# A change to a kernel

A Trainium2 kernel in raw Bass. Each change is traced through the code before it is run; then its result is given, and at the end why.

## The inputs

From the reference program:

~~~python
D_MODEL = 1024
BATCH = 1
SEQ = 256
DEPTH = 1
CHUNK = 64
GMLP_BLOCK = 128
GMLP_GROUPS = 4
GMLP_WIDTH = D_MODEL
GMLP_GROUP_DIM = GMLP_WIDTH // GMLP_GROUPS
SB_HEADS = 16
SB_HEAD_DIM = 64
SB_WIDTH = SB_HEADS * SB_HEAD_DIM
SB_QBLOCK = 128
D_FF = 2816
N_BRANCHES = 2
D_IN = 2 * GMLP_WIDTH + 3 * SB_WIDTH + N_BRANCHES * D_MODEL
EPS = 1e-6
DEPTH_2 = 2
N_MIXERS = 4
HEAD_DIM = 128
GLA_HEADS = 4
GLA_DK = D_MODEL // 2 // GLA_HEADS
GLA_DV = D_MODEL // GLA_HEADS
GLA_GATE_RANK = 16
GLA_GATE_NORMALIZER = 16.0
GLA_COLS = (GLA_HEADS * GLA_DK, GLA_HEADS * GLA_DK, GLA_HEADS * GLA_DV, GLA_HEADS * GLA_DV, GLA_GATE_RANK)
MOBA_HEADS = D_MODEL // HEAD_DIM
MOBA_BLOCK = 256
MOBA_TOPK = 3
MOBA_QCHUNK = 16
MOBA_COLS = (D_MODEL, D_MODEL, D_MODEL)
ROPE_THETA = 500000.0
ROPE_DIM = HEAD_DIM // 4
NEG_INF = -1e30
GDN_HEADS = D_MODEL // HEAD_DIM
GDN_DK = HEAD_DIM
GDN_WIDTH = GDN_HEADS * GDN_DK
GDN_CONV = 4
HGRN_HEADS = 8
HGRN_F_DIM = 128
def setup_inputs(seed=0):
    out = dict(first_inputs(seed))
    for name, value in second_inputs(seed + 1).items():
        if name != "x":
            out[name + "_2"] = value
    return out
def setup_inputs(seed=0):
    import zlib
    import numpy as np
    out = dict(_drawn_inputs(seed))
    spreads = {}
    factors = {'b_gate': 5.086,
     'gmlp_ln_g': 4.105,
     'gmlp_ln_b': 3.698,
     'ff2_norm': 2.933,
     'gla_b_gk_2': 8.0,
     'gla_norm_g_2': 8.0}
    for name, (base, spread) in spreads.items():
        noise = np.random.default_rng([zlib.crc32(name.encode()), seed]).standard_normal(out[name].shape)
        drawn = base * np.exp(spread * noise) if base else spread * noise
        out[name] = __import__('jax').numpy.asarray(drawn.astype(out[name].dtype))
    for name, factor in factors.items():
        out[name] = (out[name] * factor).astype(out[name].dtype)
    return out
~~~

## The kernel

This version passes the check below. Parts that the changes do not touch are left out, as marked.

~~~python
from contextlib import ExitStack
import numpy as np
import concourse.bass as bass
from concourse import mybir
F32 = mybir.dt.float32
FR = mybir.dt.float32r
I32 = mybir.dt.int32
ALU = mybir.AluOpType
ACT = mybir.ActivationFunctionType
AX = mybir.AxisListType.X
P = 128
D = 1024
# ... lines 13 to 42 left out
def build(nc, x, ff1_norm, ff1_w_gate, ff1_w_up, ff1_w_down, mix_norm, w_in, b_gate, gmlp_ln_g, gmlp_ln_b,
# ... lines 44 to 47 left out
    with ctx:
        sems = {}
        def S(name):
            if name not in sems:
                sems[name] = ctx.enter_context(nc.semaphore("s_" + name))
            return sems[name]
# ... lines 54 to 65 left out
        neg = sb("neg", [P, 384])
# ... lines 67 to 69 left out
        ps = ctx.enter_context(nc.psum_tensor("ps", [P, 8, 512], F32))
# ... lines 71 to 90 left out
        with ExitStack() as phase:
            Q, K, V, U, VG = [sb(n, [P, 2, D], F32, phase) for n in ("Q", "K", "V", "U", "VG")]
            YAH, YAL, YBH, YBL = [sb(n, [P, 8, 256], FR, phase) for n in ("YAH", "YAL", "YBH", "YBL")]
# ... lines 94 to 96 left out
            Z = sb("Z", [P, 2, 768], F32, phase)
# ... lines 98 to 260 left out
        def reach(n):
            j = max(n + 1, 0)
            while j < len(chunks) and freed[j] <= n:
# ... lines 264 to 276 left out
        for name, (b, at, end, width, kts) in blocks.items():
            mm0_count[name] = (max(mm0_count.values()) if mm0_count else 0) + (name != "low")
# ... lines 279 to 292 left out
        def aux_use(key, split, bank=None):
# ... lines 294 to 364 left out
        def filled(key):
            return S("filled"), aux_table[key][1]
        def emptied(key):
            sem, count = aux_table[key][3]
            return S(sem), count
# ... lines 370 to 415 left out
        def pe_last_fill(key, ins):
            pe_seen["fills"] += 1
            assert aux_table[key][1] == pe_seen["fills"], key
            ins.then_inc(S("filled"), 1)
# ... lines 420 to 437 left out
        def wait_parts(key_of):
            def wait(e, part, t, kt):
                if kt % 4 == 0:
                    if part == "h":
                        e.wait_ge(*high(key_of(t, kt // 4)))
                    else:
                        e.wait_ge(*emptied(key_of(t, kt // 4)))
# ... lines 445 to 511 left out
        def pe_seven(e, f, s, j):
# ... lines 513 to 524 left out
            if first and f in SCALED_FFNS:
                e.wait_ge(*emptied(("rsb", f)))
                e.wait_ge(*((S("x_low"), 2) if f == "f1" else (S("yl"), 8)))
            elif first and f == "f3":
                e.wait_ge(S("og"), 8)
            elif first:
                e.wait_ge(*emptied(("mz", 7)))
# ... lines 532 to 636 left out
        def pe_mixer(e):
# ... lines 638 to 646 left out
            def mix(half):
                for t in range(2):
                    key = ("mix", t, half)
                    pe_wait_free(e, key)
                    e.wait_ge(*emptied("ws"))
# ... lines 652 to 657 left out
            def turn_ya(half):
                for t in range(2):
                    e.wait_ge(*emptied(("mix", t, half)))
                    pe_turn(e, ("ya", t, half), [U[:, t, half * 512 + i * P:half * 512 + (i + 1) * P]
                                                 for i in range(4)])
            run("u0")
            for half, name in ((0, "u1"), (1, "q0")):
                for now in pe_gemm(e, name, XTH, XTL):
                    if now == (0, 1):
                        mix(half)
                    elif now == (0, 3):
                        turn_ya(half)
                done.add(name)
            run("k0")
            yb = set()
            def attention():
                def turn_pair(k):
                    half, sl = k // 4, slice(k * P, k * P + P)
                    for tag in ("q", "k"):
                        for t in range(2):
                            e.wait_ge(*ev(f"{tag}{half}", t))
                    pe_turn(e, ("qk", k), [Q[:, 0, sl], Q[:, 1, sl], K[:, 0, sl], K[:, 1, sl]])
                def sums(k):
                    first, second = ps[:, 6, :].rearrange("p (a n) -> p a n", a=2), ps[:, 7, 256:512]
                    if k == 0:
# ... lines 683 to 689 stand in the diff
                        e.matmul(first, trir[:, :], part[:, :, 0:256], start=i == 0, stop=False)
                    for i, part in enumerate(high_low):
                        e.matmul(first[:, :, P:256], onesr[:, :], part[:, :, 256:384], start=False, stop=i == 1)
                    for i, part in enumerate(high_low):
                        ins = e.matmul(second.rearrange("p (a n) -> p a n", a=2), trir[:, :], part[:, :, 256:384],
                                       start=i == 0, stop=i == 1)
                    ins.then_inc(S("cum"), 1)
                def scores(k):
                    key, m = ("z", k), k % 2
                    pe_wait_free(e, key)
                    e.wait_ge(*emptied(("qk", k)))
                    for keys, queries in ((slice(256, 384), slice(0, 256)), (slice(384, 512), slice(P, 256))):
                        n = queries.start
                        for i in range(2):
                            r = slice(64 * i, 64 * i + 64)
                            o = ps[:, 4 + i, 0:256] if n == 0 else ps[:, 4 + i, 256:384]
                            ins = e.matmul(o, QK[r, m, keys], QK[r, m, queries], start=True, stop=True)
                    pe_last_fill(key, ins)
                def values(k):
                    if k % 4 == 0:
# ... lines 710 to 715 stand in the diff
                            y = ps[64 * i:64 * i + 64, 7, P * t:256]
                            z = Z[:, k % 2, 384 * i + 256 * t:384 * i + 256 + P * t]
                            ins = e.matmul(y, V[:, t, 64 * h:64 * h + 64], z, start=t == 0, stop=t == 1)
                    ins.then_inc(S("y"), 1)
                turn_pair(0)
                yield
                for k in range(8 + 1):
                    if "gb1" in done and "squash" not in done:
                        done.add("squash")
                        for _ in range(2):
                            yield
                    if k > 0:
# ... lines 728 to 744 stand in the diff
                run(name, side=side)
            wait_ya = wait_parts(lambda t, half: ("ya", t, half))
            for name in ("wa0", "wa1"):
                run(name, YAH, YAL, wait_ya if name == "wa0" else None, side=side)
            def wait_yb(e, part, t, kt):
                if t == 0:
                    e.wait_ge(S("yh" if part == "h" else "yl"), kt + 1)
            def turn_m(half, both=(0, 1)):
                for t in both:
                    e.wait_ge(S("mrg"), 2 * half + t + 1)
                    pe_turn(e, ("m", t, half), [GB[:, t, half * 512 + i * P:half * 512 + (i + 1) * P]
                                                for i in range(4)])
            for now in pe_gemm(e, "wb0", YBH, YBL, wait_yb):
                if now is None:
                    advance(side)
                else:
                    while not {2 * now[1], 2 * now[1] + 1} <= yb:
                        advance(side)
            while side:
                advance(side)
            for now in pe_gemm(e, "wb1", YBH, YBL, None, 4):
                if now == (0, 3):
                    turn_m(0)
            for now in pe_gemm(e, "wo0", YAH, YAL, wait_parts(lambda t, half: ("m", t, half)), 4):
                if now in ((0, 1), (0, 2)):
# ... lines 770 to 774 left out
        def pe_gla(e):
# ... lines 776 to 793 left out
            def gates():
# ... lines 795 to 816 left out
                def head_out(h):
# ... lines 818 to 823 left out
                    e.wait_ge(*emptied(("st", h)))
# ... lines 825 to 828 left out
                for h in range(5):
                    if h < 4:
                        while ("gk1", "gv1")[h // 2] not in done:
# ... lines 832 to 839 left out
                    if h == 2 or h == 4:
                        while f"gg{h // 2 - 1}" not in done:
# ... lines 842 to 852 left out
            while side:
# ... lines 854 to 859 left out
        def pe_moba(e):
            done, pt, ot = set(), set(), set()
            def heads():
# ... lines 863 to 868 left out
                for i in range(8 + 1):
                    if i < 8:
                        m, key = i % 2, ("mz", i)
                        pe_wait_free(e, key)
                        e.wait_ge(*emptied(("mqk", i)))
# ... lines 874 to 883 left out
                    if i + 1 < 8:
                        while f"mk{(i + 1) // 4}" not in done:
# ... lines 886 to 891 left out
            def values():
                for h0 in range(0, 8, 2):
                    while h0 + 1 not in pt or f"mv{h0 // 4}" not in done:
                        yield
                    b = 7
                    if h0 % 4 == 0:
                        for t in range(2):
                            e.wait_ge(*ev(f"mv{h0 // 4}", t))
                    if h0 >= 2:
                        e.wait_ge(S("vl"), h0 // 2)
                    for h in range(h0, h0 + 2):
                        e.wait_ge(*emptied(("mpt", h)))
                        o = ps[:, b, 256 * (h - h0):256 * (h - h0) + 256]
                        e.matmul(o, MV[:, 0, h * P:(h + 1) * P], PT[:, h, 0:256], start=True, stop=False)
                        ins = e.matmul(o[:, P:256], MV[:, 1, h * P:(h + 1) * P], PT[:, h, 256:384], start=False,
                                       stop=True)
                    ins.then_inc(S("mo"), 1)
                    ot.update((h0, h0 + 1))
                    yield
# ... lines 911 to 918 left out
            for name in ("mq1", "mk1", "mv0", "mv1"):
                pe_plain(e, name, XTH, XTL, side=side)
                done.add(name)
                if name == "mv0":
                    side.append(values())
            for now in pe_gemm(e, "mo0", OTH, OTL, wait_ot):
                if now is None:
                    advance(side)
                else:
                    while not {2 * now[1], 2 * now[1] + 1} <= ot:
# ... lines 929 to 932 left out
            while side:
# ... lines 934 to 953 left out
        def act_program(e):
# ... lines 955 to 959 left out
            def high_to(last):
                while at_chunk["next"] <= min(last, len(chunks) - 1):
# ... lines 962 to 966 left out
                    e.activation(wh_of(j)[:, 0:m], source(j), ACT.Copy).then_inc(S("wh"), 1)
                    at_chunk["next"] += 1
            def more():
                high_to(lead(at_chunk["step"] - 1))
# ... lines 971 to 996 left out
            def split(key, dst, src):
                e.wait_ge(*filled(key))
                e.activation(dst, src, ACT.Copy).then_inc(high(key)[0], 1)
            def high_x(key, k):
                return e.activation(XTH[:, k, rows(key[2])], turned_piece(key, k), ACT.Copy, scale=gcol[:, k:k + 1])
            def split_x(stage, t, half):
                key = ("x", stage, t, half)
                if stage == 1:
                    e.wait_ge(*filled(key))
# ... lines 1006 to 1026 left out
            def ffn(f, stage, halves, rs_stage, side):
# ... lines 1028 to 1066 left out
                def copy_part(name, t, dst):
                    e.wait_ge(*product(name, t))
                    e.activation(dst, ps[:, bank_of(name, t), 256:512], ACT.Copy).then_inc(S("part"), 1)
                def high_h(i):
                    e.wait_ge(S("hsum"), len(NARROW) * FFNS.index(f) + i + 1)
                    e.activation(HH[:, 4 + 2 * i:6 + 2 * i, :].rearrange("p a n -> p (a n)"), HB[:, 2 + i % 2, :],
                                 ACT.Copy).then_inc(S("hh"), 1)
                def high_sums(s):
                    e.wait_ge(S("ssum"), PAIRS * FFNS.index(f) + s + 1)
                    e.activation(sums_of(f, s)[0], SG[:, SEVEN[f][s] % 2, :], ACT.Copy).then_inc(S("sh"), 1)
                for t in block(f"{f}g0", 4):
# ... lines 1078 to 1080 left out
                    if t == 0:
                        while left:
# ... lines 1083 to 1098 left out
                for t in block(f"{f}d0", 0, MORE):
                    if t is None:
# ... lines 1101 to 1105 left out
                        if at_chunk["step"] == last_seven(f):
                            e.wait_ge(S("used"), last_seven(f) + 1)
                            e.activation(SG[:, 0, :], ps[:, SEVEN_BANKS[0], :], ACT.Copy).then_inc(S("taken"), 1)
# ... lines 1109 to 1132 left out
            def mixer():
                done = set()
                def plain(name, dst, half, side):
                    for t in block(name):
                        if t is None:
                            advance(side)
                        elif t == 0:
                            e.wait_ge(*product(name, t))
                            e.activation(dst[:, t, cols(half)], ps[:, bank_of(name, t), :], ACT.Copy,
# ... lines 1142 to 1163 left out
                for t in block("u0"):
                    if t is not None:
                        if t == 0:
                            e.wait_ge(*emptied("ws"))
                        gelu("u0", U, 0, t)
                steps = 0
                for t in block("u1"):
                    if t is None:
                        if steps == 2:
                            split_ya(0)
                        steps += 1
                    else:
                        gelu("u1", U, 1, t)
                steps = 0
                for t in block("q0"):
                    if t is None:
                        if steps == 2:
                            split_ya(1)
                        steps += 1
                    elif t == 0:
                        e.wait_ge(*product("q0", 0))
                        e.activation(Q[:, 0, cols(0)], ps[:, bank_of("q0", 0), :], ACT.Copy,
                                     scale=rs[:, 0:1]).then_inc(ev("q0", 0)[0], 1)
                tables("natural_log_exp_and_others")
                plain("k0", K, 0, ())
                yb = set()
                def attention():
                    def copy_pair(k):
                        if k >= 2:
                            e.wait_ge(*filled(("z", k - 2)))
# ... lines 1194 to 1199 stand in the diff
                        if "gb1" in done and "squash" not in done:
                            done.add("squash")
                            tables("sigmoid_and_others")
                            for tag, dst in (("ga", GA), ("gb", GB)):
                                for t in range(2):
                                    for half in range(2):
                                        e.wait_ge(*ev(f"{tag}{half}", t))
                                    e.activation(dst[:, t, :], dst[:, t, :], ACT.Sigmoid).then_inc(
                                        S(f"gate_{tag}"), 1)
                            tables("natural_log_exp_and_others")
                            more()
                            for _ in range(2):
                                yield
                        if k > 0:
                            e.wait_ge(S("cumz"), k)
                            e.activation(Z[:, (k - 1) % 2, :], Z[:, (k - 1) % 2, :], ACT.Exp).then_inc(S("w"), 1)
                        more()
                        if k < 8:
                            if k > 0:
                                e.wait_ge(S("spl"), k)
                            e.wait_ge(*emptied(("z", k)))
                            a = own(e.activation(SP_, Z[:, k % 2, :], ACT.Abs))
                            e.wait_ge(S("act"), a)
                            a = own(e.activation(SP_, SP_, ACT.Exp, scale=-1.0))
                        yield
# ... lines 1225 to 1235 stand in the diff
                            e.wait_ge(S("spd"), k + 1)
# ... lines 1237 to 1246 stand in the diff
                side = [attention()]
                for name, dst, half in (("v0", V, 0), ("q1", Q, 1), ("k1", K, 1), ("v1", V, 1)):
                    plain(name, dst, half, side)
                for name in ("ga0", "ga1", "gb0", "gb1", "wa0", "wa1"):
                    no_readout(name, 0, side)
                    done.add(name)
                def split_m(half):
                    for t in range(2):
                        key = ("m", t, half)
                        split(key, YAH[:, hsl(half), rows(t)], aux4(key))
                b, at, end, width, kts = blocks["wb0"]
                for j in range(at, end):
                    high_to(lead(j - 2))
                    at_chunk["step"] = j
                    while not {2 * (j - at), 2 * (j - at) + 1} <= yb:
                        advance(side)
                    advance(side)
                while side:
                    advance(side)
                for t in block("wb1", 4):
                    if t == 0:
                        split_m(0)
                for t in block("wo0", 4):
                    if t == 0:
                        split_m(1)
                for t in block("wo1", 4):
# ... lines 1273 to 1281 left out
            def gla():
                done = set()
                def copy_first(name, dst, at):
                    e.wait_ge(*product(name, 0))
                    e.activation(dst[:, 0, at], ps[:, bank_of(name, 0), :], ACT.Copy).then_inc(ev(name, 0)[0], 1)
# ... lines 1287 to 1294 left out
                e.activation(wgkh[:, :], wgk[:, :], ACT.Copy).then_inc(S("wgkh"), 1)
                e.wait_ge(S("used"), blocks["low"][2])
                e.activation(lowTH[:, :], ps[0:16, bank_of("low", 0), 0:256], ACT.Copy).then_inc(S("lowh"), 1)
# ... lines 1298 to 1301 left out
                def gates():
                    for pair in range(2):
                        key = ("la", pair)
                        e.wait_ge(*emptied(key))
# ... lines 1306 to 1309 left out
                        a = own(e.activation(both, both, ACT.Exp, scale=-1.0))
# ... lines 1311 to 1313 left out
                    for pair in range(2):
# ... lines 1315 to 1317 left out
                        e.activation(LAT[:, two, :], E1[:, two, :], ACT.Exp, scale=1.0 / 16.0).then_inc(S("eg"), 1)
                        e.wait_ge(S("eg"), 4 * pair + 1)
                        e.activation(E1[:, two, :], E1[:, two, :], ACT.Exp, scale=-1.0 / 16.0).then_inc(S("eg"), 1)
                        e.activation(EC1[:, two, :], CUM[:, two, P:256], ACT.Exp, scale=1.0 / 16.0).then_inc(S("eg"), 1)
                        e.activation(EK0[:, two, :], EK0[:, two, :], ACT.Exp, scale=1.0 / 16.0).then_inc(S("eg"), 1)
# ... lines 1323 to 1331 left out
                    for h in range(5):
                        if h < 4:
                            while ("gk1", "gv1")[h // 2] not in done:
# ... lines 1335 to 1340 left out
                        if h == 2 or h == 4:
                            while f"gg{h // 2 - 1}" not in done:
# ... lines 1343 to 1345 left out
                for name in ("gq0", "gk0", "gq1", "gk1"):
                    for t in block(name):
                        if t is None:
                            advance(side)
                        else:
                            dst = QT if name[1] == "q" else KT
                            e.wait_ge(*product(name, t))
                            e.activation(dst[:, 2 * int(name[2]) + t, :], ps[:, bank_of(name, t), 256:512],
                                         ACT.Copy).then_inc(S("gpart"), 1)
# ... lines 1355 to 1372 left out
                while side:
# ... lines 1374 to 1381 left out
            def moba():
                done, pt, ot = set(), set(), set()
                parts = (slice(0, P), slice(P, 384))
                def copy_first(name, dst, half):
                    e.wait_ge(*product(name, 0))
                    e.activation(dst[:, 0, cols(half)], ps[:, bank_of(name, 0), :], ACT.Copy).then_inc(
                        ev(name, 0)[0], 1)
                def heads():
                    def copy_head(i):
                        if i >= 2:
                            e.wait_ge(*filled(("mz", i - 2)))
                        e.wait_ge(*filled(("mqk", i)))
                        e.activation(QKT[:, i % 2, :], ps[:, aux_bank(("mqk", i)), :], ACT.Copy).then_inc(
                            emptied(("mqk", i))[0], 1)
                    copy_head(0)
                    yield
                    for i in range(8 + 1):
                        more()
                        if i < 8:
                            e.wait_ge(S("mx"), i + 1)
                            for t, c in enumerate(parts):
                                e.activation(PR[:, i % 2, c], PR[:, i % 2, c], ACT.Exp, bias=mx[:, i, 2 + t:3 + t],
                                             accum_out=mx[:, i, 4 + t:5 + t]).then_inc(S("ex"), 1)
                        if i > 0:
                            key = ("mpt", i - 1)
                            e.wait_ge(*filled(key))
                            e.activation(PT[:, i - 1, :], ps[:, aux_bank(key), 0:384], ACT.Copy).then_inc(
                                emptied(key)[0], 1)
# ... lines 1410 to 1412 left out
                        more()
                        if i + 1 < 8:
                            while f"mk{(i + 1) // 4}" not in done:
# ... lines 1416 to 1419 left out
                def values():
                    for h0 in range(0, 8, 2):
                        while h0 + 1 not in pt or f"mv{h0 // 4}" not in done:
                            yield
                        e.wait_ge(S("mo"), h0 // 2 + 1)
                        e.activation(OTH[:, h0:h0 + 2, :].rearrange("p a n -> p (a n)"), ps[:, 7, :],
                                     ACT.Copy).then_inc(S("vh"), 1)
                        ot.update((h0, h0 + 1))
                        yield
# ... lines 1429 to 1439 left out
                for name, dst, half in (("mq1", MQ, 1), ("mk1", MK, 1), ("mv0", MV, 0), ("mv1", MV, 1)):
# ... lines 1441 to 1446 left out
                    if name == "mv0":
                        side.append(values())
                b, at, end, width, kts = blocks["mo0"]
                for j in range(at, end):
                    high_to(lead(j - 2, 2 if j > at + 1 else 0))
                    at_chunk["step"] = j
                    for _ in range(2):
                        while not {2 * (j - at), 2 * (j - at) + 1} <= ot:
# ... lines 1455 to 1461 left out
                while side:
# ... lines 1463 to 1466 left out
            e.activation(gcol, ps[:, 2, 0:8], ACT.Copy).then_inc(S("gcol"), 1)
            e.wait_ge(S("gcol"), 1)
            def high_half(j, h):
                e.wait_ge(S(f"raw{j}" if h else f"raw{j}first"), 16)
                e.activation(wh_of(j)[:, cols(h)], raw[:, j, cols(h)], ACT.Copy).then_inc(S("wh" if h else "wh_first"), 1)
            key = ("x", 1, 0, 0)
            e.wait_ge(*filled(key))
# ... lines 1474 to 1497 left out
        def dve_program(e):
# ... lines 1499 to 1504 left out
            def weight_sums(j):
# ... lines 1506 to 1511 left out
                if load_of[j] % NR:
                    slot = load_of[j - 1] % NR
                    e.tensor_tensor(t13.rearrange("p (a n) -> p a n", a=2), raw[:, slot:slot + 2, cols(1)],
                                    a.rearrange("p (a n) -> p a n", a=2), ALU.subtract).then_inc(S("wsum"), 1)
                else:
                    own(e.tensor_tensor(t13[:, cols(0)], a[:, cols(1)], a[:, cols(0)], ALU.subtract))
                    e.tensor_tensor(t13[:, cols(1)], b[:, cols(1)], a[:, cols(1)], ALU.subtract).then_inc(S("wsum"), 1)
# ... lines 1519 to 1521 left out
                e.tensor_tensor(t24[:, cols(1)], b[:, cols(0)], t24[:, cols(0)], ALU.subtract).then_inc(S("wchain"), 1)
            def low_to(last):
                while at_chunk["next"] <= min(last, len(chunks) - 1):
# ... lines 1525 to 1529 left out
                    e.tensor_tensor(wl_of(j)[:, 0:m], source(j), wh_of(j)[:, 0:m].bitcast(F32),
                                    ALU.subtract).then_inc(S("wl"), 1)
                    at_chunk["next"] += 1
            def more():
                low_to(lead(at_chunk["step"] - 1))
# ... lines 1535 to 1564 left out
            def low(key, dst, src, top):
                e.wait_ge(*high(key))
                e.tensor_tensor(dst, src, top.bitcast(F32), ALU.subtract).then_inc(emptied(key)[0], 1)
            def low_piece(key, k):
                t = key[2]
                return e.scalar_tensor_tensor(XTL[:, k, rows(t)], turned_piece(key, k), gcol[:, k:k + 1],
                                              XTH[:, k, rows(t)].bitcast(F32), ALU.mult, ALU.subtract)
            def low_x(stage, t, half):
                key = ("x", stage, t, half)
                if stage == 1:
# ... lines 1575 to 1577 left out
                    ins.then_inc(emptied(key)[0], 1)
# ... lines 1579 to 1601 left out
            def layer_norm(name, t, half, stage):
# ... lines 1603 to 1611 left out
                for h in range(2):
                    own(e.scalar_tensor_tensor(X[:, t, cols(h)], X[:, t, cols(h)], mv[:, t, 0:1], gbc[:, cols(h)],
                                               ALU.subtract, ALU.mult))
# ... lines 1615 to 1625 left out
            def ffn(f, stage, halves, side):
# ... lines 1627 to 1635 left out
                def low_narrow(i):
                    top = HH[:, 4 + 2 * i:6 + 2 * i, :].rearrange("p a n -> p (a n)")
                    e.wait_ge(S("hh"), len(NARROW) * FFNS.index(f) + i + 1)
                    e.tensor_tensor(HL[:, 4 + 2 * i:6 + 2 * i, :].rearrange("p a n -> p (a n)"), HB[:, 2 + i % 2, :],
                                    top.bitcast(F32), ALU.subtract).then_inc(S("hl"), 1)
                def row_sums(i):
# ... lines 1642 to 1644 left out
                    e.tensor_tensor(s3, a11, a21, ALU.subtract)
                    wait_own()
                    own(e.tensor_tensor(s2, s1, a11, ALU.subtract))
                    wait_own()
                    e.tensor_tensor(s4, a12, s2, ALU.subtract).then_inc(S("ssum"), 1)
# ... lines 1650 to 1671 left out
                def low_sums(s):
                    top, low_part = sums_of(f, s)
                    e.wait_ge(S("sh"), PAIRS * FFNS.index(f) + s + 1)
                    e.tensor_tensor(low_part, SG[:, SEVEN[f][s] % 2, :], top.bitcast(F32), ALU.subtract).then_inc(
                        S("sl"), 1)
                def roots(f):
                    return ps[:, aux_bank(("rsb", f)), 0:256].unsqueeze(1).broadcast_to([P, 2, 256])
                def narrow():
                    for i, (c0, n) in enumerate(NARROW):
# ... lines 1681 to 1683 left out
                        for t in block(f"{f}g{c0}"):
                            if t is not None:
                                both_parts(f"{f}g{c0}", t, 4 * k + t + 1, SG[:, i % 2, half[t]])
                                if t == 1 and f in SCALED_FFNS:
                                    for r in range(2):
                                        e.wait_ge(*ev(f"{f}g{c0}", r))
                                    if i == 0:
                                        e.wait_ge(*filled(("rsb", f)))
# ... lines 1692 to 1703 left out
                        for t in block(f"{f}u{c0}"):
# ... lines 1705 to 1708 left out
                            if t == 1:
                                for r in range(2):
                                    e.wait_ge(*ev(f"{f}u{c0}", r))
                                if f in SCALED_FFNS:
                                    v = HB[:, 2 + i % 2, :].rearrange("p (a n) -> p a n", a=2)
                                    ins = e.scalar_tensor_tensor(v, v, 0.5, roots(f), ALU.mult, ALU.mult)
                                    if i == len(NARROW) - 1:
                                        ins.then_inc(emptied(("rsb", f))[0], 1)
                                        e.wait_ge(*emptied(("rsb", f)))
# ... lines 1718 to 1726 left out
                for t in block(f"{f}g0", 4):
                    if t is None:
                        advance(side)
                    while t == 0 and left:
# ... lines 1731 to 1787 left out
            def rotary():
# ... lines 1789 to 1804 left out
                for a, grid in ((a2, 20), (a1, 9), (a0, -2)):
                    nearest(a, ang, grid)
                    both(al if grid == -2 else ang, ang, a, ALU.subtract)
# ... lines 1808 to 1814 left out
                for a, c in ((a2, cs[2]), (a1, cs[1]), (a2, cs[1]), (a1, cs[0]), (a0, cs[0])):
# ... lines 1816 to 1819 left out
                    both(pr, pr, rd, ALU.subtract)
# ... lines 1821 to 1823 left out
                e.tensor_tensor(pr, acc, rd, ALU.subtract).then_inc(S("turns"), 1)
# ... lines 1825 to 1829 left out
                e.tensor_tensor(a2, acc, rd, ALU.subtract).then_inc(S("turns"), 1)
# ... lines 1831 to 1836 left out
            def mixer():
# ... lines 1838 to 1848 left out
                def group_norms(half, t):
# ... lines 1850 to 1861 left out
                    for i, c in groups:
                        own(e.scalar_tensor_tensor(VG[:, t, c], VG[:, t, c], LNB[:, i, 6:7], gbc[:, c],
                                                   ALU.subtract, ALU.mult))
# ... lines 1865 to 1884 left out
                e.wait_ge(*filled("ws"))
                e.tensor_copy(WT[:, :, :], aux4("ws")).then_inc(emptied("ws")[0], 1)
                def mixed(half):
                    for t in range(2):
                        key = ("mix", t, half)
                        e.wait_ge(*filled(key))
                        e.wait_ge(*ev(f"u{half}", t))
                        if half == 0 and t == 0:
                            e.wait_ge(S("bs"), 16)
                        for g in range(2):
                            gg = 2 * half + g
                            c = slice(256 * gg, 256 * gg + 256)
                            ins = e.scalar_tensor_tensor(U[:, t, c], ps[:, aux_bank(key), 256 * g:256 * g + 256],
                                                         bs[:, gg:gg + 1], U[:, t, c], ALU.add, ALU.mult)
                        ins.then_inc(emptied(key)[0], 1)
                def low_ya(half):
                    for t in range(2):
                        key = ("ya", t, half)
                        low(key, YAL[:, hsl(half), rows(t)], aux4(key), YAH[:, hsl(half), rows(t)])
                no_readout("u0")
                for half, name in ((0, "u1"), (1, "q0")):
                    steps = 0
                    for t in block(name):
                        if t is None:
                            if steps == 0:
                                mixed(half)
                            elif steps == 2:
                                low_ya(half)
                            steps += 1
                        elif t == 1 and name == "q0":
                            second("q0", Q, 0)
# ... lines 1916 to 1921 stand in the diff
                            done.add("squash")
                            more()
                            for _ in range(2):
                                yield
                        if k > 0:
                            z = Z[:, (k - 1) % 2, :].rearrange("p (a n) -> p a n", a=2)
                            first = ps[:, 6, :].rearrange("p (a n) -> p a n", a=2)
                            second = ps[:, 7, 256:512].rearrange("p (a n) -> p a n", a=2)
                            e.wait_ge(S("cum"), k)
                            e.tensor_tensor(z[:, :, 0:256], z[:, :, 0:256], first, ALU.subtract)
                            e.tensor_tensor(z[:, :, 256:384], z[:, :, 256:384], second, ALU.subtract).then_inc(
                                S("cumz"), 1)
                        if k < 8:
                            key = ("z", k)
                            if k >= 2:
                                e.wait_ge(S("y"), k - 1)
                            e.wait_ge(*filled(key))
                            e.scalar_tensor_tensor(Z[:, k % 2, :].rearrange("p (a n) -> p a n", a=2), ps[:, 4:6, 0:384],
                                                   0.125, neg[:, :].unsqueeze(1).broadcast_to([P, 2, 384]),
                                                   ALU.mult, ALU.add).then_inc(emptied(key)[0], 1)
                        more()
                        yield
# ... lines 1944 to 1964 stand in the diff
                    plain(name, dst, half, side)
                def gate(name, dst, half, bias, t):
                    o = product_of(name, t)
                    e.scalar_tensor_tensor(dst[:, t, cols(half)], o, rs[:, t:t + 1], bias[:, cols(half)],
                                           ALU.mult, ALU.add).then_inc(ev(name, t)[0], 1)
                for tag, dst, bias, sem, load in (("ga", GA, gbc, "gbc", 3), ("gb", GB, bbc, "bbc", 2)):
                    for half in range(2):
                        for t in block(f"{tag}{half}"):
                            if t is None:
                                advance(side)
                            else:
                                if half == 0 and t == 0:
                                    e.wait_ge(S(sem), 16 * load)
                                gate(f"{tag}{half}", dst, half, bias, t)
                        done.add(f"{tag}{half}")
                def gated(name, dst, tag, half, t):
                    o = product_of(name, t)
                    e.wait_ge(S(f"gate_{tag}"), t + 1)
                    e.tensor_tensor(dst[:, t, cols(half)], o, dst[:, t, cols(half)], ALU.mult).then_inc(
                        ev(name, t)[0], 1)
                for half in range(2):
                    for t in block(f"wa{half}"):
                        if t is None:
                            advance(side)
                        else:
# ... lines 1990 to 2002 left out
                for j in range(at, end):
                    low_to(lead(j - 2))
                    at_chunk["step"] = j
                    while not {2 * (j - at), 2 * (j - at) + 1} <= yb:
# ... lines 2007 to 2011 left out
                while side:
# ... lines 2013 to 2036 left out
            def gla():
# ... lines 2038 to 2050 left out
                e.tensor_tensor(wgkl[:, :], wgk[:, :], wgkh[:, :].bitcast(F32), ALU.subtract).then_inc(S("wgkl"), 1)
                e.wait_ge(S("lowh"), 1)
                e.tensor_tensor(lowTL[:, :], ps[0:16, bank_of("low", 0), 0:256], lowTH[:, :].bitcast(F32),
                                ALU.subtract).then_inc(ev("low", 0)[0], 1)
# ... lines 2055 to 2058 left out
                def gates():
                    e.wait_ge(S("bgk"), 16)
                    for pair in range(2):
                        key = ("la", pair)
                        e.wait_ge(*filled(key))
# ... lines 2064 to 2067 left out
                        ins.then_inc(emptied(key)[0], 1)
                    yield
                    for pair in range(2):
# ... lines 2071 to 2073 left out
                        own(e.scalar_tensor_tensor(both[0], both[0], 0.0, both[1], ALU.min, ALU.subtract))
# ... lines 2075 to 2082 left out
                        e.tensor_tensor(halves[0], halves[1], halves[1][:, :, 63:64].broadcast_to([P, 4, P]),
                                        ALU.subtract)
                        e.tensor_tensor(EK0[:, two, :], CUM[:, two, 127:128].broadcast_to([P, 2, P]),
                                        CUM[:, two, 0:P], ALU.subtract).then_inc(S("cg"), 1)
                        yield
                    scale = 128.0 ** -0.5
                    for pair in range(2):
                        while f"gk{pair}" not in done:
# ... lines 2091 to 2102 left out
                    def head_scores(h):
# ... lines 2104 to 2107 left out
                        e.wait_ge(*filled(key))
# ... lines 2109 to 2111 left out
                        e.copy_predicated(STm[:, m, 0:2, :], cumL[:, :].bitcast(I32).unsqueeze(1).broadcast_to([P, 2, P]),
                                          o[:, 0:256].rearrange("p (t n) -> p t n", t=2))
                        e.tensor_copy(STm[:, m, 2, :], o[:, 256:384]).then_inc(emptied(key)[0], 1)
# ... lines 2115 to 2129 left out
                    for h in range(5):
                        if h < 4:
                            while ("gk1", "gv1")[h // 2] not in done:
# ... lines 2133 to 2139 left out
                        if h == 2 or h == 4:
                            while f"gg{h // 2 - 1}" not in done:
# ... lines 2142 to 2166 left out
                while side:
# ... lines 2168 to 2177 left out
            def moba():
# ... lines 2179 to 2184 left out
                def rope(name, dst, half, count):
# ... lines 2186 to 2198 left out
                    for t in range(2):
                        e.tensor_tensor(x1[:, t], r0[:, t], r1[:, t], ALU.subtract)
                        ins = e.tensor_tensor(x2[:, t], r2[:, t], r3[:, t], ALU.add)
                    ins.then_inc(S("rope"), 1)
                def heads():
                    scale = 128.0 ** -0.5
                    yield
                    for i in range(8 + 1):
                        m = i % 2
                        if i < 8:
                            key = ("mz", i)
                            e.wait_ge(*filled(key))
                            if i >= 2:
                                e.wait_ge(*filled(("mpt", i - 2)))
                            e.scalar_tensor_tensor(PR[:, m, :], ps[:, aux_bank(key), 0:384], scale, neg2[:, :],
                                                   ALU.mult, ALU.add).then_inc(emptied(key)[0], 1)
                            e.wait_ge(*emptied(key))
# ... lines 2216 to 2219 left out
                        more()
# ... lines 2221 to 2230 left out
                        more()
                        if i + 1 < 8:
                            while f"mk{(i + 1) // 4}" not in done:
# ... lines 2234 to 2236 left out
                def values():
                    for h0 in range(0, 8, 2):
                        while h0 + 1 not in pt or f"mv{h0 // 4}" not in done:
                            yield
                        e.wait_ge(S("vh"), h0 // 2 + 1)
                        top = OTH[:, h0:h0 + 2, :].rearrange("p a n -> p (a n)")
                        e.tensor_tensor(OTL[:, h0:h0 + 2, :].rearrange("p a n -> p (a n)"), ps[:, 7, :],
                                        top.bitcast(F32), ALU.subtract).then_inc(S("vl"), 1)
                        ot.update((h0, h0 + 1))
                        yield
# ... lines 2247 to 2260 left out
                for name, dst, half, count in (("mq1", MQ, 1, 2), ("mk1", MK, 1, 3), ("mv0", MV, 0, None),
# ... lines 2262 to 2270 left out
                    if name == "mv0":
                        side.append(values())
                b, at, end, width, kts = blocks["mo0"]
                for j in range(at, end):
                    low_to(lead(j - 2, 2 if j > at + 1 else 0))
                    at_chunk["step"] = j
                    while not {2 * (j - at), 2 * (j - at) + 1} <= ot:
# ... lines 2278 to 2289 left out
                while side:
                    advance(side)
            def low_half(j, h):
                top = wh_of(j)[:, cols(h)]
                e.wait_ge(S("wh" if h else "wh_first"), j + 1)
                e.tensor_tensor(wl_of(j)[:, cols(h)], raw[:, j, cols(h)], top.bitcast(F32), ALU.subtract).then_inc(
# ... lines 2296 to 2302 left out
            low_piece(("x", 1, 0, 0), 3).then_inc(emptied(("x", 1, 0, 0))[0], 1)
# ... lines 2304 to 2317 left out
        def pool_program(e):
# ... lines 2319 to 2356 left out
            fill(neg[:, :], 0.0)
            keep(neg[:, 0:128], ALU.is_ge, -1, -1, 1, P, NEG)
            keep(neg[:, 256:384], ALU.is_ge, -1, -1, 1, P, NEG)
# ... lines 2360 to 2400 left out
            e.dma_start(gbc[:, :].rearrange("p (a b) -> p a b", a=4),
                        gla_norm_g[0].partition_broadcast(P).unsqueeze(1).broadcast_to([P, 4, 256])).then_inc(
# ... lines 2403 to 2452 left out
~~~

## The check

Each version is built for the chip and then run in the instruction-level simulator with its race detector on. The run must end, and the outputs must be finite and agree with the reference within bounds. A version can fail by a data race, a semaphore race, a deadlock, NaN or inf, wrong values, a read of memory that it has not written, or a refusal by the build. The simulator fills memory that was never written with NaN and refuses most reads of bytes that still belong to an earlier tile.

## Change 1, to the kernel above

~~~diff
--- before.py
+++ after.py
@@ -683,7 +683,6 @@
                         e.wait_ge(S("trr"), 2)
                     else:
                         e.wait_ge(S("cumz"), k)
-                        e.wait_ge(S("yl"), k)
                     e.wait_ge(S("spl"), k + 1)
                     high_low = [part[:, :].rearrange("p (a n) -> p a n", a=2) for part in (SPH, SPL)]
                     for i, part in enumerate(high_low):
@@ -710,6 +709,8 @@
                         for t in range(2):
                             e.wait_ge(*ev(f"v{k // 4}", t))
                     e.wait_ge(S("w"), k + 1)
+                    if k > 0:
+                        e.wait_ge(S("yl"), k)
                     for t in range(2):
                         for i in range(2):
                             h = 2 * k + i
@@ -728,17 +729,19 @@
                         sums(k - 1)
                     if k < 8:
                         scores(k)
+                    if k >= 2:
+                        values(k - 2)
                     yield
                     yield
-                    if k > 0:
-                        while f"v{(k - 1) // 4}" not in done:
-                            yield
-                        values(k - 1)
+                    if k >= 2:
+                        yb.add(k - 2)
+                    if k == 8:
+                        values(7)
                     if k + 1 < 8:
                         turn_pair(k + 1)
                     yield
-                    if k > 0:
-                        yb.add(k - 1)
+                    if k == 8:
+                        yb.add(7)
                     yield
             side = [attention()]
             for name in ("v0", "q1", "k1", "v1", "ga0", "ga1", "gb0", "gb1"):
@@ -1194,6 +1197,10 @@
                         e.wait_ge(*filled(("qk", k)))
                         e.activation(QK[:, k % 2, :], ps[:, aux_bank(("qk", k)), :], ACT.Copy).then_inc(
                             emptied(("qk", k))[0], 1)
+                    def high_y(k):
+                        e.wait_ge(S("y"), k + 1)
+                        e.activation(YBH[:, k, :], ps[:, 7, 0:256], ACT.Copy).then_inc(S("yh"), 1)
+                        yb.add(k)
                     copy_pair(0)
                     yield
                     for k in range(8 + 1):
@@ -1225,11 +1232,10 @@
                         if k < 8:
                             e.wait_ge(S("act"), a)
                             e.activation(SP_, SP_, ACT.Ln, bias=1.0).then_inc(S("ln"), 1)
+                        if k >= 2:
+                            high_y(k - 2)
                         more()
                         yield
-                        if k > 0:
-                            while f"v{(k - 1) // 4}" not in done:
-                                yield
                         if k < 8:
                             if k > 0:
                                 e.wait_ge(S("cum"), k)
@@ -1237,10 +1243,8 @@
                             e.activation(SPH[:, :], SP_, ACT.Copy).then_inc(S("sph"), 1)
                         more()
                         yield
-                        if k > 0:
-                            e.wait_ge(S("y"), k)
-                            e.activation(YBH[:, k - 1, :], ps[:, 7, 0:256], ACT.Copy).then_inc(S("yh"), 1)
-                            yb.add(k - 1)
+                        if k == 8:
+                            high_y(7)
                         if k + 1 < 8:
                             copy_pair(k + 1)
                         yield
@@ -1916,6 +1920,11 @@
                 plain("k0", K, 0, ())
                 yb = set()
                 def attention():
+                    def low_y(k):
+                        e.wait_ge(S("yh"), k + 1)
+                        e.tensor_tensor(YBL[:, k, :], ps[:, 7, 0:256], YBH[:, k, :].bitcast(F32),
+                                        ALU.subtract).then_inc(S("yl"), 1)
+                        yb.add(k)
                     yield
                     for k in range(8 + 1):
                         if "gb1" in done and "squash" not in done:
@@ -1944,21 +1953,17 @@
                         if k < 8:
                             e.wait_ge(S("ln"), k + 1)
                             e.scalar_tensor_tensor(SP_, Z[:, k % 2, :], 0.0, SP_, ALU.max, ALU.add).then_inc(S("spd"), 1)
+                        if k >= 2:
+                            low_y(k - 2)
                         more()
                         yield
-                        if k > 0:
-                            while f"v{(k - 1) // 4}" not in done:
-                                yield
                         if k < 8:
                             e.wait_ge(S("sph"), k + 1)
                             e.tensor_tensor(SPL[:, :], SP_, SPH[:, :].bitcast(F32), ALU.subtract).then_inc(S("spl"), 1)
                         more()
                         yield
-                        if k > 0:
-                            e.wait_ge(S("yh"), k)
-                            e.tensor_tensor(YBL[:, k - 1, :], ps[:, 7, 0:256], YBH[:, k - 1, :].bitcast(F32),
-                                            ALU.subtract).then_inc(S("yl"), 1)
-                            yb.add(k - 1)
+                        if k == 8:
+                            low_y(7)
                         yield
                 side = [attention()]
                 for name, dst, half in (("v0", V, 0), ("q1", Q, 1), ("k1", K, 1), ("v1", V, 1)):
~~~

### Trace

1. The hunks, in order.
 - PE `sums`: drops `e.wait_ge(S("yl"), k)`. It writes bank 6 and bank 7 columns 256:512.
 - PE `values`: gains `if k > 0: e.wait_ge(S("yl"), k)`. It writes bank 7 columns 0:256 from V and Z slot k % 2.
 - PE loop: `values(k - 2)` now follows `scores(k)`, and `values(7)` sits in the third segment of k = 8. The `while f"v..." not in done` loop goes and the `yb.add` calls move.
 - ACT: `high_y(k)` (wait `y`, read bank 7 0:256, write YBH[:, k], inc `yh`) runs in segment 1 of iteration k+2, and for 7 in segment 3 of k = 8. The `v` loop goes.
 - DVE: `low_y(k)` does the same with `yh`, YBL and `yl`, also without the loop.

2. Coverage. k = 2..8 gives values(0)..values(6), and k = 8 adds values(7). ACT and DVE use the same indices. `y`, `yh` and `yl` each end at 8 in ascending order, so `wait_yb`, which asks for `kt + 1` up to 8, is met. `high_y` and `low_y` keep the old operands and shapes, so no new operand form appears.

3. Does dropping the `v` loop block PE on its own unfinished product? The wb0 loop consumes two yb entries per chunk, `{2 * (j - at), 2 * (j - at) + 1}`, so a block has four chunks and about four advances. The first yield and four yields each for k = 0 and k = 1 make the top of k = 2 advance 10. Blocks v0, q1, k1, v1 take advances 1-4, 5-8, 9-12, 13-16. values(0) therefore falls in k1, after v0. values(4) is at k = 6, advance 26, after v1. With this count, `ev("v0")` and `ev("v1")` do not wait on later PE work. The body of `run` is left out, but the margins are 5 and 9 advances.

4. Is there a cycle through Z? DVE at iteration k waits `cum` k, increments `cumz`, waits `y` k-1, then overwrites Z[k % 2].
 - At k = 2, DVE needs `y` >= 1 from values(0). That waits `w` >= 1, given by ACT at iteration 1, and no `yl`.
 - At k = 5, values(3) waits `w` >= 4 (ACT iteration 4) and `yl` >= 3 (low_y(2), DVE iteration 4).
 - At k = 8, values(6) needs `w` >= 7 and `yl` >= 6. values(7) needs `w` >= 8 and `yl` >= 7, from low_y(6) in segment 1 of k = 8.
 Each of these depends on earlier work, so no cycle closes. Z[k % 2] is read by values(k-2) before `y` k-1 releases it, while ACT's Exp at iteration k works on the other slot.

5. Can `sums(k-1)` now strike bank 7 while y(k-3) is still being read? It waits `S("spl")` >= k. DVE gives that count in segment 2 of iteration k-1, after low_y(k-3) in segment 1 of its strict FIFO. low_y(k-3) itself waits `yh` >= k-2, after ACT's read. For k = 3: low_y(0) is in DVE iteration 2, then the SPL write makes `spl` 3, then sums(2) starts. The kernel counts a pair of DVE reads by an increment on the second alone (`cumz`), so the later increment covers the earlier read. The removed wait is replaced by `spl`.

6. Do the accumulation bits suffer? `second` uses start at i = 0 and stop at i = 1, and that group is complete before values begins. Within values, the t = 0 matmuls start on partitions 0-63 and 64-127, which are separate quadrants, and t = 1 adds. By the Trainium skill's PSUM page, start clears bits and not data, so the finished sums in columns 256:512 survive. Values are not harmed this way.

7. Is PE's y write ordered with DVE's read of the new sums? PE at k = 2 issues:
 - `sums(1)`, whose last matmul makes `cum` 2;
 - `scores(2)`, in banks 4 and 5;
 - `values(0)`, which waits `ev("v0", t)` and `S("w")` >= 1, then writes `ps[64 * i:64 * i + 64, 7, P * t:256]`.
 DVE at k = 2 issues `e.wait_ge(S("cum"), k)` with k = 2, subtracts `first` (bank 6), then reads `second = ps[:, 7, 256:512]` and increments `cumz` to 2.

8. Which wait could put that read before values(0)? `cumz` >= 2 is what would show it.
 - `w` >= 1 comes from ACT after `cumz` >= 1 only.
 - scores(2) waits for QK, which ACT copies at the end of iteration 1, and for the z banks through `pe_wait_free`, whose body is left out. The prior z user is emptied at DVE iteration 1. `emptied(("z", 2))` comes later, after filling by scores(2) itself.
 - `ev("v0", t)` was given during v0.
 None carries `cumz` 2. In the old order, values(1) at k = 2 waited `w` >= 2, which ACT gives only after `cumz` 2, so the bank was quiet. That protection left with the shift from k-1 to k-2.

9. Does the read precede by some reverse order? DVE's `y` wait at k >= 2 stands after the subtraction and its `cumz` increment, so it does not hold the read back until values is done. Neither side waits for the other. The byte ranges are disjoint, but the bank is the same and both accesses cover all four quadrants.

10. A middle and the last trip. At k = 5, sums(4) makes `cum` 5 and values(3) waits `w` 4 and `yl` 3, both from iteration 4. DVE reads bank 7 after `cum` 5. At k = 8 there is no scores call, so values(6), waiting `w` 7 and `yl` 6, stands directly behind sums(7) while DVE first works through 512 elements of bank 6 and then reads bank 7. The pair is open on all seven trips. Two engines in one bank and quadrant at once is the PSUM collision of the Trainium skill's PSUM page, which says disjoint columns do not help.

11. ACT's y read against the same DVE read: high_y(k-2) follows the Exp, which waits `cumz` k, so it is ordered after it. low_y waits `yh`, so ACT and DVE do not meet there. values(k-2) against readers of y(k-3) is closed by `yl` >= k-2.

12. Weighing. Index coverage, Z reuse, y byte reuse and the waits hold. The fault is bank 7: PE writing y(k-2) with DVE reading the suffix sums k-1, unordered from k = 2 on. The bytes do not overlap, so a finished run would be numerically right. What remains open is whether the two streams are caught in the same bank. The forecast is a PSUM bank conflict reported as a race, first at k = 2 or on a later trip.

Verdict before the run: it fails with a data race (chance of passing: 23 in 100).

### Result

The version failed with a data race.

~~~text
PsumBankConflict: PSUM bank conflict (core 0): DVE READ(ps) and the earlier PE WRITE(ps) both use PSUM bank 7, partitions 0-31, and nothing orders them: the earlier instruction is PE instruction #1447 and engine DVE is only synchronized with PE instructions through #1440.
Prior Instruction I-2777 :  PE Matmult out=[dt.float32@ps_set+3712:[[4096, 64], [1, 128]]] in=[dt.float32@Z_set+256:[[1536, 128], [1, 128]], dt.float32@V_set+1024:[[2048, 128], [1, 64]]] start_tensor_calc=False stop_tensor_calc=True tile_size=(128, 64) tile_position=(0, 0) 
Current Instruction I-11779 : DVE TensorTensor out=[dt.float32@Z_set+1024:[[1536, 128], [384, 2], [1, 128]]] in=[dt.float32@Z_set+1024:[[1536, 128], [384, 2], [1, 128]], dt.float32@ps_set+3840:[[4096, 128], [1, 256]]] op=AluOpType.subtract  update:S[s_cumz]++1
~~~

## Trying a fix

Steps 7, 8 and 10 found this fault: PE's Matmult into `ps` is a t = 0 product of `values`, and DVE's TensorTensor at `ps_set+3840` is the `second` subtraction that increments `cumz`. A repair can put `values(k)` behind `cumz` at k + 2, capped at 8.

~~~diff
--- before.py
+++ after.py
@@ -710,4 +710,5 @@
                             e.wait_ge(*ev(f"v{k // 4}", t))
                     e.wait_ge(S("w"), k + 1)
+                    e.wait_ge(S("cumz"), min(k + 2, 8))
                     if k > 0:
                         e.wait_ge(S("yl"), k)
~~~

DVE increments `cumz` only after both sum reads, so `values` finds bank 7 quiet. For `values(7)` the count is 8, the last one given. The new risk is a cycle, since PE now waits for DVE in the same segment. DVE gives `cumz` before it waits for `y`, and needs only `sums(k - 1)`, already issued, so none should close there. The left-out weight pacing and a hidden second conflict remain small risks; a pass is likely. Chance of passing: 86 in 100.

The patched version passed the check.

The pass confirms that the added `cumz` wait orders the pair and closes no cycle; the patched version was not run on a chip. The cause's "a t = 0 product" is false: `V_set+1024` and column 128 make it t = 1. The patch cures the fault and keeps the shift and the dropped `yl` wait. It gives up the overlap of `values(k - 2)` with DVE's subtraction. For `values(7)`, `w` 8 already implied `cumz` 8.

## Why change 1 failed

The deciding rule is bank × quadrant, not bytes, and it comes from the Trainium skill's PSUM page. In the original kernel `values(k - 1)` waited `w` >= k, hence `cumz` k, so DVE had read the new sums before PE wrote y to the bank. A chip would be harmed if the accesses overlap: that page measured `PSUM_COLLISION` and wrong reads for TensorE write against VectorE read.

The trace in hindsight. The forecast was right. Steps 7 and 8 decided it, naming the writer, the reader, the trip k = 2 and the `w` wait that lagged one trip.

Step 12 is false in "a finished run would be numerically right": the PSUM page records that colliding readers mostly get wrong data, disjoint columns included.

The result settles step 12's doubt whether the streams must be "caught in the same bank": the message objects that nothing orders them. Steps 3 and 8 rested partly on left-out lines, the bodies of `run` and `pe_wait_free`; the message confirms step 8. The patched version keeps the loops and the `yl` wait as change 1 left them, and its pass bears out steps 3 and 5: the check finds no deadlock without the `v` loop and no conflict where `spl` stands in for `yl`.

To carry over. When a software pipeline moves a matmul group to a later trip, list every other engine's access to the same PSUM bank and quadrants, disjoint columns included, and check that each of them, the newest included, is still ordered either before the group or after it; a wait tied to the group's own index falls behind by the shift.
